# A change to a kernel

A Trainium2 kernel in Tile. Each change is traced through the code before it is run; then its result is given, and at the end why.

## The inputs

From the reference program:

~~~python
D_MODEL = 1024
BATCH = 1
SEQ = 2048
DEPTH = 1
DEC_BATCH = 8
DEC_SEQ = 16
PAST_LEN = 1024
CHUNK = 64
D_CONV = D_MODEL // 2
D_ATTN = D_MODEL - D_CONV
N_HEADS = 8
HEAD_DIM = D_ATTN // N_HEADS
CONV_WIDTH = 31
D_FF = -(-8 * D_MODEL // (3 * 256)) * 256
IN_COLS = 2 * D_CONV + 3 * D_ATTN + N_HEADS
Q_BLOCK = 128
EPS = 1e-6
NEG_INF = -1e30
kernel_name = 'hybrid_conformer_conv_fox_adaln_step'
_drawn_inputs = setup_inputs
def setup_inputs(seed: int = 0) -> dict:
    key = jax.random.key(seed)
    ks = jax.random.split(key, 24)
    def nrm(k, shape, scale):
        return jax.random.normal(k, shape, jnp.float32) * scale
    L = DEPTH
    return {
        'x_prompt': nrm(ks[0], (BATCH, SEQ, D_MODEL), 1.0),
        'x_sample': nrm(ks[1], (DEC_BATCH, DEC_SEQ, D_MODEL), 1.0),
        'cache_k': nrm(ks[2], (L, DEC_BATCH, PAST_LEN, N_HEADS, HEAD_DIM), 1.0),
        'cache_v': nrm(ks[3], (L, DEC_BATCH, PAST_LEN, N_HEADS, HEAD_DIM), 1.0),
        'cache_logf': jax.nn.log_sigmoid(2.0 + nrm(ks[4], (L, DEC_BATCH, PAST_LEN, N_HEADS), 1.0)),
        'state_conv': nrm(ks[5], (L, DEC_BATCH, CONV_WIDTH - 1, D_CONV), 0.5),
        'c_prompt': nrm(ks[6], (BATCH, D_MODEL), 1.0),
        'c_sample': nrm(ks[7], (DEC_BATCH, D_MODEL), 1.0),
        'w_ada': nrm(ks[8], (L, D_MODEL, 6 * D_MODEL), D_MODEL ** -0.5),
        'b_ada': nrm(ks[9], (L, 6 * D_MODEL), 0.02),
        'norm1_g': 1.0 + nrm(ks[10], (L, D_MODEL), 0.02),
        'w_in': nrm(ks[11], (L, D_MODEL, IN_COLS), D_MODEL ** -0.5),
        'b_f': 2.0 + nrm(ks[12], (L, N_HEADS), 0.5),
        'q_norm_g': 1.0 + nrm(ks[13], (L, N_HEADS, HEAD_DIM), 0.02),
        'k_norm_g': 1.0 + nrm(ks[14], (L, N_HEADS, HEAD_DIM), 0.02),
        'conv_w': nrm(ks[15], (L, CONV_WIDTH, D_CONV), CONV_WIDTH ** -0.5),
        'conv_b': nrm(ks[16], (L, D_CONV), 0.02),
        'conv_ln_g': 1.0 + nrm(ks[17], (L, D_CONV), 0.02),
        'conv_ln_b': nrm(ks[18], (L, D_CONV), 0.02),
        'w_out': nrm(ks[19], (L, D_MODEL, D_MODEL), D_MODEL ** -0.5),
        'norm2_g': 1.0 + nrm(ks[20], (L, D_MODEL), 0.02),
        'w_gate': nrm(ks[21], (L, D_MODEL, D_FF), D_MODEL ** -0.5),
        'w_up': nrm(ks[22], (L, D_MODEL, D_FF), D_MODEL ** -0.5),
        'w_down': nrm(ks[23], (L, D_FF, D_MODEL), D_FF ** -0.5),
    }
def setup_inputs(seed=0):
    import zlib
    import numpy as np
    out = dict(_drawn_inputs(seed))
    spreads = {}
    factors = {'norm1_g': 2.95,
     'q_norm_g': 8.0,
     'k_norm_g': 3.02,
     'conv_b': 6.087,
     'conv_ln_g': 8.0,
     'conv_ln_b': 8.0,
     'norm2_g': 4.48,
     'cache_logf': 2.792}
    for name, (base, spread) in spreads.items():
        noise = np.random.default_rng([zlib.crc32(name.encode()), seed]).standard_normal(out[name].shape)
        drawn = base * np.exp(spread * noise) if base else spread * noise
        out[name] = __import__('jax').numpy.asarray(drawn.astype(out[name].dtype))
    for name, factor in factors.items():
        out[name] = (out[name] * factor).astype(out[name].dtype)
    return out
~~~

## The kernel

This version passes the check below. Parts that the changes do not touch are left out, as marked.

~~~python
from contextlib import ExitStack, contextmanager
import concourse.bass as bass
import concourse.tile as tile
from concourse import mybir
F32 = mybir.dt.float32
F32R = mybir.dt.float32r
BF16 = mybir.dt.bfloat16
I32 = mybir.dt.int32
AF = mybir.ActivationFunctionType
ALU = mybir.AluOpType
AX = mybir.AxisListType
PSUM = bass.MemoryType.PSUM
DRAM = bass.MemoryType.DRAM
P = 128
D = 1024
CB = D // P
T = 2048
NTP = T // P
NT = NTP + 1
TT = NT * P
NS = 8
QS = 16
H = 8
HD = 64
NP = H // 2
PAST = 1024
DC = 512
CW = 31
HIST = CW - 1
FF = 2816
NF = FF // P
EPS = 1e-6
NEG = -1e30
NB = 384
BLOCKS1 = [(b, min(b + NB, TT)) for b in range(0, TT, NB)]
CHUNKS = [(0, 384), (384, 768), (768, 1152), (1152, 1536), (1536, 1920), (1920, 2048), (2048, 2176)]
HALVES = [(0, 368), (368, 736), (736, 1096), (1096, 1456), (1456, 1816), (1816, 2176)]
NW = 368
PAIRS = [(HALVES[i][0], HALVES[i][1] - HALVES[i][0]) for i in (0, 2, 4)]
KC = [(0, 4), (4, 8), (8, 11)]
QK_TAPS = 7.5
BANKS = {"u": 3, "cv": 2, "tr": 2, "ss": 1}
STEPS = [(p, qb) for p in range(NP) for qb in range(4)]
AHEAD = 32
LEAD = 48
FIRST = 2
BACK = 1.0
MAXIMA_BY, BACK_BY = 30, 100
PLAIN = {0: 0, 1: 1, 6: 3}
SUMS = {3: 0, 2: 1, 4: 2, 5: 3}
BANK8 = ("u", "cv", "tr", "u", "ss", "u", "cv", "tr")
OUT_ORDER = (4, 5, 6, 7, 0, 1, 2, 3)
AUX = 96
def f32(ap):
    return ap.bitcast(F32)
@contextmanager
def later(tc, by):
    tc.cur_priority += by
    try:
        yield
    finally:
        tc.cur_priority -= by
def weave(*items):
    live = [[g, max(1, n), 0] for g, n in items]
    while live:
        it = min(live, key=lambda x: (x[2] + 0.5) / x[1])
        try:
            next(it[0])
            it[2] += 1
        except StopIteration:
            live.remove(it)
def together(*gens):
    live = list(gens)
    while live:
        live = [g for g in live if next(g, 1) is None]
        if live:
            yield
def drain(gen):
    for _ in gen:
        pass
def newton_rsqrt(nc, y, t, v, steps, pin=lambda ins: None):
    for _ in range(steps):
        pin(nc.vector.scalar_tensor_tensor(t, y, -0.5, y, ALU.mult, ALU.mult))
        pin(nc.vector.tensor_tensor(t, t, v, ALU.mult))
        pin(nc.vector.scalar_tensor_tensor(y, t, 1.5, y, ALU.add, ALU.mult))
def rsqrt(nc, pool, v, tag):
    shape = list(v.shape)
    y = pool.tile(shape, F32, tag=tag + "y", name=tag + "y")
    t = pool.tile(shape, F32, tag=tag + "t", name=tag + "t")
    nc.vector.tensor_scalar(y.bitcast(I32), v.bitcast(I32), 1, None, ALU.arith_shift_right)
    nc.vector.tensor_scalar(y.bitcast(I32), y.bitcast(I32), -1, 0x5F3759DF, ALU.mult, ALU.add)
    newton_rsqrt(nc, y, t, v, 3)
    return y
def sample_view(ap):
    return ap.rearrange("p (s q) -> p s q", s=NS)
def per_stream(ap):
    return ap.unsqueeze(2).broadcast_to([P, NS, QS])
class Layer:
    def __init__(self, tc, a):
        self.tc, self.nc, self.a = tc, tc.nc, a
    def pool(self, name, bufs, **kw):
        return self.tc.tile_pool(name=name, bufs=bufs, reuse_waits="tile", **kw)
    def bank(self, tag, name, shape=(P, 512)):
        return self.ps.tile(list(shape), F32, tag=tag, name=name, bufs=BANKS[tag])
    def wide(self, name, dt=F32R, shape=(P, D)):
        return self.big.tile(list(shape), dt, tag="W", name=name)
    def pin(self, ins):
        if self.pinned is not None:
            self.after(ins, self.pinned)
        self.pinned = ins
    def tables(self, name, last):
        self.after(self.nc.scalar.preload_act_table_set(name), last)
    def after(self, ins, last):
        self.tc.add_manual_dep(
            ins.ins, last.ins.name,
            mybir.DependencyInfo(mybir.DependencyClass.NoSync, mybir.DependencyReason.DATA), reason="order")
    def run(self, stop=99):
# ... lines 118 to 120 left out
        with ExitStack() as ctx:
            d = self.dram = ctx.enter_context(tc.tile_pool(name="dram", bufs=1, space=DRAM))
# ... lines 123 to 126 left out
            self.h_d = d.tile([P, CB, 2, TT], F32, name="h_d")
            self.u_d = d.tile([P, 4, HIST + T], F32, name="u_d")
            self.y_d = d.tile([P, 4, TT], F32, name="y_d")
            self.q_d = d.tile([H, P, T], F32, name="q_d")
            self.k_d = d.tile([H, P + 2, T], F32, name="k_d")
            self.cat_d = d.tile([P, CB, TT], F32, name="cat_d")
            self.x1_d = d.tile([P, CB, TT], F32, name="x1_d")
            self.ht_d = d.tile([P, 3, 7, 4, NW], F32, name="ht_d")
            self.r_d = d.tile([len(HALVES), P, NW], F32, name="r_d")
            self.gt_d = d.tile([P, 3, 7, NF // 2, NW], F32, name="gt_d")
            self.sup_d = d.tile([NF, 4, P, 512], F32, name="sup_d")
            self.sdn_d = d.tile([3, 4, 4, P, 512], F32, name="sdn_d")
            self.bias_d = d.tile([4, NS * H, PAST // 4], F32, name="bias_d")
            self.biasn_d = d.tile([NS * H, QS], F32, name="biasn_d")
            self.qs_d = d.tile([P, NP, P], F32, name="qs_d")
            self.sum_d = d.tile([NP, 4, 4, 512], F32, name="sum_d")
            self.inv_d = d.tile([NP, 4, 2, 512], F32, name="inv_d")
# ... lines 144 to 160 left out
    def load_constants(self, later=False):
        nc, c, a = self.nc, self.cst, self.a
        def load(name, shape, pool=c):
            t = pool.tile(shape, F32, name=name)
            (nc.sync if later else nc.gpsimd).dma_start(t, a[name])
            return t
# ... lines 167 to 179 left out
        self.mod = [self.keep.tile([P, CB, 9], F32, name=f"mod{i}") for i in range(6)]
        self.logf = c.tile([P, NT, H], F32, name="logf")
        self.off = c.tile([P, 5, H], F32, name="off")
        self.ones = c.tile([P, P], F32, name="ones")
        nc.vector.memset(self.ones, 1.0)
        self.mean = c.tile([P, P], F32, name="mean")
        nc.vector.memset(self.mean, 1.0 / (32 * DC))
    def silu_c(self, sp):
        nc = self.nc
        cT = sp.tile([P, CB, 9], F32, name="cT", bufs=1)
        nc.sync.dma_start(cT, self.a["cT"])
        self.sT = self.cst.tile([P, CB, 32], F32, name="sT")
        nc.vector.memset(self.sT, 0.0)
        sg = sp.tile([P, CB, 9], F32, name="sgc", bufs=1)
        nc.scalar.activation(sg, cT, AF.Sigmoid)
        nc.vector.tensor_tensor(self.sT[:, :, 0:9], cT, sg, ALU.mult)
    def ada_load(self, i, c, ws):
        for v, w in zip(i, ws):
            self.nc.sync.dma_start(w, self.a["w_ada"][v * CB + c].rearrange("p k m -> p (k m)"))
        return ws
    def ada(self, i, c, ws, sp, pm):
# ... lines 201 to 206 left out
        m = sp.tile([P, 2 * P], F32, tag="mada", name="mada", bufs=1)
# ... lines 208 to 217 left out
    def ada_rest(self, sp):
        nc, a = self.nc, self.a
        for c in range(CB):
            pm = None
            for h in range(2):
                w = sp.tile([P, 4, 512], F32, tag="wa4", name="wa4", bufs=1)
# ... lines 224 to 230 left out
            m = sp.tile([P, 512], F32, tag="ma4", name="ma4", bufs=1)
# ... lines 232 to 241 left out
    def open_input(self):
        self.L, self.R, self.LC, self.RS = (ExitStack() for _ in range(4))
        self.cst = self.L.enter_context(self.pool(name="cst", bufs=1))
        self.lp = self.L.enter_context(self.pool(name="lp", bufs=1))
        self.cv = self.LC.enter_context(self.pool(name="conv", bufs=1))
        self.hp = self.R.enter_context(self.pool(name="hp", bufs=16, side="right"))
        self.stage = self.RS.enter_context(self.pool(name="stage", bufs=3, side="right"))
        self.nconv, self.conv, self.conv_done, self.credit, self.todo = 0, None, 0, 0, []
        self.lf_bank = "tr"
        self.uS = self.cv.tile([P, 4, NS, HIST + QS], F32, name="uS")
    def split(self, wp, c0, w, c, nm, lo_engine):
        nc = self.nc
        raw = self.stage.tile([P, D], F32, tag="st", name="wraw")
        nc.sync.dma_start(raw[:, :w], self.a["w_in"][c * P:(c + 1) * P, c0:c0 + w])
        hi, lo = ((wp.tile([P, w], F32R, name=f"{nm}{k}{c}") if wp else self.wide(f"{nm}{k}{c}")) for k in "hl")
        nc.scalar.activation(hi, raw[:, :w], AF.Copy)
        lo_engine.tensor_tensor(lo, raw[:, :w], f32(hi), ALU.subtract)
        return hi, lo
    def project_u_v(self, ctx):
# ... lines 261 to 266 left out
        def mm_u(pz, j, c, h, n):
            hi, lo = Wu[c]
            m = slice(j * P, (j + 1) * P)
            for k, (w, x) in enumerate(((hi, h[0]), (lo, h[0]), (hi, h[1]))):
                nc.tensor.matmul(pz[:, :n], w[:, m], x[:, :n], start=(c == 0 and k == 0), stop=(c == CB - 1 and k == 2))
        def gate(pa, pg, j, b0, b1):
            n, npr = b1 - b0, min(b1, T) - b0
            sg = sp.tile([P, NB], F32, tag="sg", name="sg")
            self.gated = nc.scalar.activation(sg[:, :n], pg[:, :n], AF.Sigmoid)
            u = sp.tile([P, NB], F32, tag="u", name="u")
            self.pin(nc.vector.tensor_tensor(u[:, :npr], pa[:, :npr], sg[:, :npr], ALU.mult))
            nc.sync.dma_start(self.u_d[:, j, HIST + b0:HIST + b0 + npr], u[:, :npr])
            if npr < n:
                self.pin(nc.vector.tensor_tensor(self.uS[:, j, :, HIST:], sample_view(pa[:, npr:n]), sample_view(sg[:, npr:n]), ALU.mult))
        def project_v(b0, b1, hs, done):
            for i, t in enumerate(range(b0 // P, b1 // P)):
                m = slice(i * P, (i + 1) * P)
                for half, (c0, c1) in enumerate(((0, 260), (260, 520))):
# ... lines 285 to 291 left out
                    v = sp.tile([P, 260], F32, tag="v", name="v")
# ... lines 293 to 300 left out
        def load(c):
            i = (0, 1)
            return self.ada_load(i, c, [self.wide("wada", F32) if c < 3 else ep.tile([P, D], F32, tag="wa", name="wada") for _ in i])
# ... lines 304 to 321 left out
        zero = sp.tile([P, 4, HIST], F32, tag="u", name="zero")
        nc.vector.memset(zero, 0.0)
        nc.sync.dma_start(self.u_d[:, :, 0:HIST], zero)
        bf = sp.tile([P, H], F32, name="bf", bufs=1)
# ... lines 326 to 336 left out
        for bi, (b0, b1) in enumerate(BLOCKS1):
# ... lines 338 to 347 left out
            if b1 == TT:
                self.Wqk = []
                for j in range(CB):
                    raw = stage.tile([P, D], F32, tag="st", name="wqraw")
# ... lines 352 to 365 left out
    def conv_state(self, xp):
        nc, a = self.nc, self.a
        raw = xp.tile([P, 4 * NS * HIST], F32, tag="st", name="straw")
        nc.sync.dma_start(raw, a["stT"])
        nc.gpsimd.tensor_copy(self.uS[:, :, :, 0:HIST].rearrange("p j s k -> p (j s) k"),
                              raw.rearrange("p (j k) -> p j k", k=HIST))
        out = xp.tile([P, 4 * NS, HIST], F32, tag="st", name="uout")
        nc.gpsimd.tensor_copy(out, self.uS[:, :, :, QS:].rearrange("p j s k -> p (j s) k"))
        nc.sync.dma_start(a["o_conv_s"], out.rearrange("p j k -> p (j k)"))
        nc.sync.dma_start(a["o_conv_p"], self.u_d[:, :, T:])
    def h_block(self, b0, b1, xp, sp, hp, ep=None):
# ... lines 377 to 379 left out
        ss = sp.tile([P, 4], F32, tag="ss", name="ss")
        for i in range(m):
            x = xp.tile([P, D], F32, tag="st", name="x") if xp else self.wide("x", F32)
# ... lines 383 to 385 left out
        r, t = (sp.tile([P, 4], F32, tag="rs" + k, name="rs" + k)[:, :m] for k in "yt")
# ... lines 387 to 396 left out
        for i in range(m):
            dg = sp.tile([P, P], F32, tag="dg", name="dg")
            nc.gpsimd.tensor_scalar(dg, self.ident, r[:, i:i + 1], 0.0, ALU.mult, ALU.add)
            nc.tensor.matmul(pr[:, i * P:(i + 1) * P], self.ones, dg, start=True, stop=True)
        R = sp.tile([P, NB], F32, tag="R", name="R")
        nc.scalar.copy(R[:, :n], pr[:, :n])
        yield
        for c in range(CB):
            hx = hp.tile([P, 2, NB], F32R, tag="hx", name="hx")
            hh, hl = hx[:, 0], hx[:, 1]
            h = (ep or hp).tile([P, NB], F32, tag="h", name="h", bufs=4 if ep else 3)
# ... lines 408 to 419 left out
    def project_q_k(self):
        tc, nc, a = self.tc, self.nc, self.a
        hp = self.hp
        W = self.Wqk
        raw = self.stage.tile([P, 4, P], F32, tag="st", name="constraw")
# ... lines 425 to 427 left out
        self.hsel = self.lp.tile([P, 2, P], F32R, name="hsel")
        nc.scalar.copy(self.hsel, raw[:, 0:2])
        self.masks = self.cst.tile([P, 3, P], F32R, name="masks")
# ... lines 431 to 436 left out
        def load(b0, b1):
            n = b1 - b0
            hs = []
            for c in range(CB):
                hx = hp.tile([P, 2, NB], F32R, tag="hx", name="hqx")
                nc.sync.dma_start(f32(hx[:, :, :n]), self.h_d[:, c, :, b0:b1])
                hs.append((hx[:, 0], hx[:, 1]))
            return hs
        def product(j, hs, n):
# ... lines 446 to 452 left out
            zs = zp.tile([P, NB], F32, tag="z", name="zs", bufs=13)
            nc.scalar.copy(zs[:, :n], z[:, :n])
            sq = zp.tile([P, NB], F32, tag="sq", name="sq", bufs=5)
            nc.scalar.activation(sq[:, :n], z[:, :n], AF.Square)
            return zs, sq
        def sums(ss, w, sqs, n):
            for g in range(NP):
                nc.tensor.matmul(ss[32 * g:32 * g + 32, :n], self.hsum[:, w, :], sqs[g][:, :n], start=(w == 0), stop=(w == 1),
                                 tile_position=(0, 32 * g))
        def finish(b0, b1, zs, ss, sqs, tag):
            n = b1 - b0
            sums(ss, 1, sqs, n)
            v = zp.tile([P, NB], F32, tag="v", name="rv", bufs=1)[:, :n]
            self.pin(nc.vector.tensor_scalar(v, ss[:, :n], 1.0 / HD, EPS, ALU.mult, ALU.add))
            y = zp.tile([P, NB], F32, tag="y", name="ry", bufs=1)[:, :n]
# ... lines 468 to 470 left out
            newton_rsqrt(nc, y, zp.tile([P, NB], F32, tag="t", name="rt", bufs=1)[:, :n], v, 1, self.pin)
            rh = zp.tile([P, NB], F32R, tag="rh", name="rh", bufs=1)[:, :n]
            nc.scalar.activation(rh, y, AF.Copy)
            yield
            X = zp.tile([P, NB], F32R, tag="X", name="X")
            self.pin(nc.vector.scalar_tensor_tensor(X[:, :n], f32(rh), self.himask[:, 0:1], y, ALU.mult, ALU.subtract))
            yield
            for g in range(NP):
                for w in range(2):
                    if w == 0 or 2 * n > 512:
                        bank, at = self.bank(tag, "R"), 0
                    R = bank[:, at:at + n]
# ... lines 483 to 485 left out
                    y = zp.tile([P, NB], F32, tag="qn", name="qn")
                    nc.vector.scalar_tensor_tensor(y[:, :n], zs[w][g][:, :n], self.gain[:, w, g:g + 1], R, ALU.mult, ALU.mult)
                    parts = zp.tile([P, 2, NB], F32R, tag="qp", name="qp")
# ... lines 489 to 523 left out
    def log_forget(self, t0, t1, sp):
# ... lines 525 to 527 left out
        e, d, z, r = (sp.tile([P, 32], F32, tag="lf" + i, name="lf" + i, bufs=1)[:, :n] for i in "edzr")
# ... lines 529 to 553 left out
        sums = sp.tile([P, 2, 4, H], F32, tag="lfs", name="lfs", bufs=1)
# ... lines 555 to 565 left out
        hi = sp.tile([P, 4, H], F32R, tag="lfh", name="lfh", bufs=1)
        parts = sp.tile([P, 2, 4, H], F32, tag="lfp", name="lfp", bufs=1)
# ... lines 568 to 573 left out
        ct = sp.tile([64, P], F32, tag="lft", name="lft", bufs=1)
        nc.scalar.copy(ct, pt[:64, :])
        for w in range(2):
            for i in range(4):
                r0 = (w * 4 + i) * H
                nc.sync.dma_start(self.k_d[:, P + w, (t0 + i) * P:(t0 + i + 1) * P], ct[r0:r0 + H, :])
    def parts(self, taps, done):
        self.conv_part(taps, done)
        for g in self.todo[:]:
            if next(g, 1):
                self.todo.remove(g)
    def conv_part(self, taps, done):
        self.credit = min(self.credit, 1) + taps
        while self.credit > 0:
            if self.conv is None:
                if self.nconv == len(CHUNKS) or CHUNKS[self.nconv][1] > done:
                    return
                self.conv = self.conv_taps(self.nconv)
                self.nconv += 1
            c0, c1 = CHUNKS[self.nconv - 1]
            self.credit -= (c1 - c0 + P) / (NB + P)
            if next(self.conv, 1):
                self.conv = None
    def conv_taps(self, ch):
# ... lines 598 to 601 left out
        for jp in range(2):
            js = slice(2 * jp, 2 * jp + 2)
            cu = cv.tile([P, 2, HIST + NB], F32, tag="cu", name="cu", bufs=3)
# ... lines 605 to 607 left out
            def shaped(ap):
                return ap[:, :n] if prompt else sample_view(ap[:, :n])
            if c1 <= 1920:
                acc = [shaped(self.bank("cv", "cv")) for _ in range(2)]
            else:
                at = cv.tile([P, 2, NB], F32, tag="ca", name="ca")
# ... lines 614 to 627 left out
    def conv_norm(self, ch, sp, bank, lane):
# ... lines 629 to 631 left out
        def tile(name, shape=(P, 256), k=""):
            return sp.tile(list(shape), F32, tag=name + lane + k, name=name)
# ... lines 634 to 637 left out
        def channel_mean(src):
            for j in range(4):
                self.pe(bank[32 * j:32 * j + 32, :n], self.ones[:, 0:32], src[j], start=True, stop=True, tile_position=(0, 32 * j))
            yield
            m = tile("cm")
            self.copy(m[:, :n], bank[:, :n])
            yield
            self.pe(bank[:, :n], self.mean, m[:, :n], start=True, stop=True)
            yield
# ... lines 647 to 681 left out
    def operands(self):
        nc, a = self.nc, self.a
        self.Z = [self.cst.tile([P, P], F32, name=f"Z_{i}") for i in range(2)]
        aux = {}
        for k, r, v in (("v", slice(AUX, AUX + 1), -1.0), ("t", slice(HD, HD + 2), 1.0)):
            aux[k] = self.lp.tile([P, P], F32, name="aux" + k)
            nc.gpsimd.memset(aux[k], 0.0)
            nc.gpsimd.memset(aux[k][r], v)
        def operand(name, k=None):
            t = self.wide(name, shape=(P, 2, 512))
            if k:
                nc.scalar.copy(t[HD:P].rearrange("r h (x c) -> r (h x) c", c=P), aux[k][HD:P].unsqueeze(1).broadcast_to([HD, 8, P]))
            return t
        self.K1, self.K2, self.Q2 = [None] * 6, [None] * 6, [None] * 4
# ... lines 696 to 698 left out
        self.M = [self.lp.tile([P, 8, 4], F32, name=f"M_{i}") for i in range(2)]
        self.maxima_of_all = self.score_maxima()
        yield from self.take(self.maxima_of_all, AHEAD)
    def attention(self, ctx):
        nc, a = self.nc, self.a
# ... lines 704 to 710 left out
        self.Vt = [self.akp.tile([P, 4, P], F32, name=f"V{i}") for i in range(5)]
        self.four = self.akp.tile([P, P], F32, name="four")
# ... lines 713 to 718 left out
        self.last_lane = None
        nback, done, units, scored = 226, 0, 0, AHEAD
        total = sum(8 * (qb + 1) for _, qb in STEPS)
        self.V = {}
        first = self.load(0)
        drain(first)
        for n, (p, qb) in enumerate(STEPS):
            parts = [(self.attend(p, qb, n), 8 * (qb + 1))]
            if n + 1 < len(STEPS):
                parts.append((self.load(n + 1), 4))
            if n == 0:
                parts.append((self.last_parts(), 12))
            if n + 1 == len(STEPS):
                parts.append((self.first_weights(), 16))
            units += 8 * (qb + 1)
            k = units + LEAD - scored
            parts.append((self.take(self.maxima_of_all, k, MAXIMA_BY), k))
            scored += k
            if n >= FIRST:
                k = int(nback * (units - quiet) / (total - quiet) / BACK) + 1 - done
                parts.append((self.take(back, k, BACK_BY), k))
                done += k
            else:
                quiet = units
            weave(*parts)
        drain(back)
        for g in range(NP):
            nc.sync.dma_start(self.cat_d[:, 4 + g, T:], self.catS[:, g].rearrange("p s q -> p (s q)"))
    def take(self, gen, k, by=0):
        for _ in range(k):
            with later(self.tc, by):
                end = next(gen, 1)
            if end:
                return
            yield
    def first_weights(self):
        for _ in range(7):
            yield
        for c in OUT_ORDER[:4]:
            self.Wout[c] = hi, lo = self.wide("woh"), self.wide("wol")
            for i in range(2):
                t = slice(512 * i, 512 * i + 512)
                raw = self.awk.tile([P, 512], F32, tag="raw", name="raw")
                self.nc.sync.dma_start(raw, self.a["w_out"][c * P:(c + 1) * P, t])
                self.parts_of(hi[:, t], lo[:, t], raw, self.nc.vector)
                yield
    def last_parts(self):
        while self.todo:
            self.parts(0, TT)
            yield
    def background(self):
# ... lines 770 to 773 left out
        with self.pool(name="cn", bufs=1) as cn:
            def lane(i):
                for ch in range(i, 9, 2):
                    while ch >= 6 and self.conv_done < TT:
                        yield
                    yield from self.conv_norm(ch, cn, halves[i], str(i))
# ... lines 780 to 789 left out
    def keys(self, p):
        nc = self.nc
        K1, K2s = [], []
        for kb in range(4):
            t = slice(kb * 512, kb * 512 + 512)
            K2 = self.K2[(4 * p + kb) % 6]
            rows = self.k_d[2 * p:2 * p + 2, :, t].rearrange("h r t -> r h t")
# ... lines 797 to 802 left out
    def load(self, n):
        nc = self.nc
        p, qb = STEPS[n]
        yield
        t = slice(qb * 512, qb * 512 + 512)
        Q1 = self.awk.tile([P, 2, 512], F32R, tag="Q1", name="Q1")
        nc.sync.dma_start(f32(Q1), self.q_d[2 * p:2 * p + 2, :, t].rearrange("h r t -> r h t"))
        self.Q1[n] = Q1
        v = self.Vt[n % 5]
        nc.sync.dma_start(v, self.a["o_v"][t].rearrange("(t p) e -> p t e", p=P)[:, :, p * P:(p + 1) * P])
        self.V.setdefault(p, []).append(v)
    def score_maxima(self):
        nc = self.nc
        self.mx, self.nscore, self.last_product = [], 0, None
        spread = None
        for n, (p, qb) in enumerate(STEPS):
# ... lines 819 to 823 left out
            if n < 2:
                nc.gpsimd.memset(Z, 0.0)
            t = slice(qb * 512, qb * 512 + 512)
            nc.sync.dma_start(f32(Q2[0:HD]), self.q_d[2 * p:2 * p + 2, 0:HD, t].rearrange("h r t -> r h t"))
            for i in range(8):
                h, j = i // 4, i % 4
                for kb in range(qb + 1):
                    diag = kb == qb
                    w = (j + 1) * P if diag else 512
                    mx = self.bank("cv", "mx")
                    self.mx.append(nc.tensor.matmul(mx[:, :w], Q2[0:AUX, h, j * P:(j + 1) * P], K2[kb][0:AUX, h, :w], start=True, stop=not diag))
                    if self.last_product:
                        self.after(self.mx[-1], self.last_product)
                    if diag:
                        nc.tensor.matmul(mx[:, w - P:w], self.masks[:, 2], self.masks[:, 0], start=False, stop=True)
                    self.last_max = nc.vector.tensor_reduce(M[:, i, kb:kb + 1], mx[:, :w], AX.X, ALU.max)
                    if spread and i * (qb + 1) + kb == 3:
                        self.spread_maxima(*spread)
                    yield 0
# ... lines 843 to 845 left out
    def spread_maxima(self, Z, Q2):
        nc, r = self.nc, slice(AUX, AUX + 8)
        pz = self.bank("cv", "pz", (P, P))
        nc.tensor.transpose(pz, Z, self.ident)
        m = self.lp.tile([P, P], F32R, tag="mrow", name="mrow", bufs=1)
        nc.vector.tensor_copy(m[r], pz[r])
        for i in range(8):
            nc.sync.dma_start(f32(Q2[AUX:AUX + 1, i // 4, i % 4 * P:(i % 4 + 1) * P]), f32(m[AUX + i:AUX + i + 1]))
    def attend(self, p, qb, n):
# ... lines 855 to 857 left out
        nkt = 4 * qb + 4
        z, held, acc, started = [], [], [], set()
        def add_up(terms, last=False):
            if not started:
                z.append(self.bank("tr", "sm"))
            behind = self.last_product
            for i, (g, o, x) in enumerate(terms):
                self.last_product = nc.tensor.matmul(z[1][32 * g:32 * g + 32, o:], self.ones[:, 0:32], x[:, o:], start=(g not in started),
                                                     stop=last and g not in [t[0] for t in terms[i + 1:]], tile_position=(0, 32 * g))
                self.after(self.last_product, behind)
                started.add(g)
        def values(kt, off, es):
            if kt == 0:
                z.append(self.bank("tr", "pv"))
            for h in range(2):
                product = nc.tensor.matmul(z[0][HD * h:HD * h + HD, off:], V[kt // 4][:, kt % 4, HD * h:HD * h + HD], es[h][:, off:],
                                           start=(kt == 0), stop=(kt == nkt - 1), tile_position=(0, HD * h))
                if h == 0:
                    self.after(product, self.last_s)
            self.last_product = product
            d = kt - 4 * qb
            if d < 0:
                if kt == 0:
                    held.extend(es)
                elif kt == 1:
                    acc.extend(wk.tile([P, 512], F32, tag="acc", name="sums", bufs=4) for h in range(2))
                if kt:
                    self.last_add = nc.gpsimd.tensor_tensor(acc[0], es[0], acc[0] if kt > 1 else held[0], ALU.add)
                    self.late(nc.vector.tensor_tensor, self.last_max)(acc[1], es[1], acc[1] if kt > 1 else held[1], ALU.add)
                return
            if d == 0:
                held[:] = [(h, 0, x) for h, x in enumerate(acc)]
            part = 2 * (d % 3 == 0 if qb else 0)
            held.extend((part + h, off, es[h]) for h in range(2))
            if d == 3:
                zc = wk.tile([P, 512], F32, tag="zc", name="zc")
                self.last_exp = nc.scalar.copy(zc, z[0])
                add_up(held, True)
                self.end_of_step(p, qb, zc, z[1])
            elif d == 1:
                n = 4 if qb else 2
                add_up(held[:n])
                del held[:n]
        for kt in range(nkt):
            off = max(0, kt - 4 * qb) * P
            kb, sl = kt // 4, slice(kt % 4 * P, kt % 4 * P + P)
            diag = kt >= 4 * qb
            es = []
            for h in range(2):
                s = self.bank("u", "s")
                first = nc.tensor.matmul(s[:, off:], K1[kb][:, h, sl], Q1[:, h, off:], start=True, stop=False)
                at = min(self.nscore + min(16 + 4 * self.nscore // 9, 42), len(self.mx) - 1)
                self.after(first, self.mx[at])
                if self.last_product:
                    self.after(first, self.last_product)
                self.nscore += 1
                self.last_s = nc.tensor.matmul(s[:, off:], K2[kb][:, h, sl], Q2[:, h, off:], start=False, stop=not diag)
                if diag:
                    self.last_s = nc.tensor.matmul(s[:, off:off + P], self.masks[:, 2], self.masks[:, 1], start=False, stop=True)
                e = wk.tile([P, 512], F32, tag="e", name="e", bufs=14)
                self.last_piece = nc.scalar.activation(e[:, off:], s[:, off:], AF.Exp)
                es.append(e)
                if h:
                    self.waiting.append((values, kt, off, es))
                    if len(self.waiting) > 2:
                        self.next_values()
                while self.due and self.nscore >= self.due[0][0]:
                    self.due.pop(0)[1]()
                yield
        if n + 1 == len(STEPS):
            while self.waiting:
                self.next_values()
    def next_values(self):
        values, *x = self.waiting.pop(0)
        values(*x)
    def end_of_step(self, p, qb, zc, sums):
        nc, wk = self.nc, self.awk
        parts = 2 if qb else 1
        r = slice(0, 64 * parts)
        sm = wk.tile([P, 512], F32, tag="sm", name="sm", bufs=1)
        self.last_exp = nc.scalar.copy(sm[r], sums[r])
        cat = self.cat_d[:, 4 + p, qb * 512:(qb + 1) * 512]
        R = wk.tile([P, 512], F32, tag="R", name="aR", bufs=1)
        if (p, qb) == STEPS[-1]:
            spread = self.bank("ss", "R")
            nc.tensor.matmul(spread, self.four, sm, start=True, stop=True)
            nc.vector.reciprocal(R, spread)
            nc.vector.tensor_tensor(zc, zc, R, ALU.mult)
            nc.gpsimd.dma_start(cat, zc)
            return
        for i in range(2 * parts):
            nc.sync.dma_start(self.sum_d[p, qb, i:i + 1], sm[32 * i:32 * i + 1])
        w = wk.tile([P, 2, 2, 4], F32, tag="inv", name="inv")
        def load():
            nc.sync.dma_start(w[:, 0:parts], self.sum_d[p, qb, 0:2 * parts].rearrange("(k h) (a c) -> a k h c", h=2, c=4))
        def invert():
            if qb:
                self.after(nc.vector.tensor_tensor(w[:, 0], w[:, 0], w[:, 1], ALU.add), self.last_max)
            self.after(nc.vector.reciprocal(w[:, 0], w[:, 0]), self.last_max)
            nc.sync.dma_start(self.inv_d[p, qb].rearrange("h (a c) -> a h c", c=4), w[:, 0])
        def back():
            for h in range(2):
                nc.sync.dma_start(R[HD * h:HD * h + HD], self.inv_d[p, qb, h:h + 1].broadcast_to([HD, 512]))
        def divide():
            self.after(nc.vector.tensor_tensor(zc, zc, R, ALU.mult), self.last_max)
            nc.sync.dma_start(cat, zc)
        self.due += [(self.nscore + k, f) for k, f in ((3, load), (8, invert), (13, back), (20, divide))]
    def late(self, op, last):
        def issue(*args, **kw):
            ins = op(*args, **kw)
            self.after(ins, last)
            return ins
        return issue
    def in_turn(self, ins):
        if self.last_lane:
            self.after(ins, self.last_lane)
        self.last_lane = ins
        return ins
    def pe(self, *args, **kw):
        return self.in_turn(self.late(self.nc.tensor.matmul, self.last_s)(*args, **kw))
    def flip(self, *args):
        return self.in_turn(self.late(self.nc.tensor.transpose, self.last_s)(*args))
    def act(self, *args, **kw):
        return self.late(self.nc.scalar.activation, self.last_piece)(*args, **kw)
    def copy(self, *args):
        return self.late(self.nc.scalar.copy, self.last_piece)(*args)
    def dve(self, name, *args, **kw):
        return self.late(getattr(self.nc.vector, name), self.last_max)(*args, **kw)
    def gp(self, *args):
        return self.late(self.nc.gpsimd.tensor_tensor, self.last_add)(*args)
    def sample_setup(self, bank):
        nc, a, sm = self.nc, self.a, self.smp
        self.Qbd = sm.tile([P, NP, NS, 2, QS], F32, name="Qbd")
        bias = sm.tile([P, PAST + NP * QS], F32, tag="S", name="bias", bufs=2)
        self.maskS = sm.tile([P, QS], F32, name="maskS")
        self.catS = sm.tile([P, NP, NS, QS], F32, name="catS")
        lf = self.smc.tile([P, 8, NS * H], F32, tag="kc", name="lfc", bufs=3)
        nc.sync.dma_start(lf, a["clfT"])
        tri = sm.tile([P, P], F32, tag="ob", name="tri2")
        nc.sync.dma_start(tri, a["tri_s"])
        sel = sm.tile([P, NS + QS], F32, name="sel")
        nc.sync.dma_start(sel, a["sel"])
        nc.sync.dma_start(self.maskS, a["maskS"])
        qS = sm.tile([P, PAST + NP * QS], F32, tag="S", name="qS", bufs=2)[:, :NP * P].rearrange("p (g t) -> p g t", g=NP)
        nc.sync.dma_start(qS, self.qs_d)
        self.En = sm.tile([32, NP, 32], F32, name="En")
        nc.gpsimd.memset(self.En, 0.0)
        self.fold = sm.tile([P, 32], F32, name="fold")
# ... lines 1006 to 1012 left out
        for h in range(2):
            o = slice(HD * h, HD * h + HD)
            nc.vector.tensor_copy(self.Qbd[o, :, :, h, :], qS[o].rearrange("p g (s q) -> p g s q", s=NS))
            yield
# ... lines 1017 to 1021 left out
        suf = sm.tile([P, 8], F32, name="suf")
# ... lines 1023 to 1035 left out
        lm = sm.tile([P, NS, H], F32, name="lm")
# ... lines 1037 to 1053 left out
    def next_keys(self, i):
        if i < 2 * NS:
            kt = self.smc.tile([P, NP, 512], F32, tag="kc", name="kc", bufs=3)
            self.nc.sync.dma_start(kt, self.a["kcT"][i // 2, :, :, i % 2 * 512:i % 2 * 512 + 512])
            self.kc.append(kt)
    def next_bias(self, b):
        if b < NS:
            S = self.smp.tile([P, PAST + NP * QS], F32, tag="S", name="S", bufs=2)
# ... lines 1062 to 1070 left out
            kS = self.smp.tile([P, NP, QS], F32, tag="kS", name="kS", bufs=2)
            self.nc.sync.dma_start(kS, self.a["o_k"][:, :, T + b * QS:T + (b + 1) * QS].rearrange("g p t -> p g t"))
            self.S.append((S, kS))
    def next_values_of(self, b):
        if b < NS:
            vs = []
            for c in range(2):
                v = self.smc.tile([P, 4, DC], F32, tag="vc", name="vc")
                self.nc.sync.dma_start(v, self.a["vc"][b, c * 512:c * 512 + 512].rearrange("(t p) e -> p t e", p=P))
                vs.append(v)
            vn = self.smp.tile([QS, DC], F32, tag="vn", name="vn")
            self.nc.sync.dma_start(vn, self.a["o_v"][T + b * QS:T + (b + 1) * QS, :])
            self.vs = vs, vn
# ... lines 1084 to 1087 left out
        def q(g):
            return self.Qbd[:, g, b].rearrange("p h q -> p (h q)")
# ... lines 1090 to 1111 left out
    def sample_values(self, b, bank):
        sm = self.smp
        S, Sn = self.scored
        vs, vn = self.vs
        mx = sm.tile([P, NP, 5], F32, tag="mx", name="mx")
        nm = sm.tile([P, NP], F32, tag="nm", name="nm")
        rs = sm.tile([P, NP], F32, tag="rsx", name="rsx")
        self.dve("tensor_reduce", mx[:, :, 0], S[:, :PAST].rearrange("p (g k) -> p g k", g=NP), AX.X, ALU.max)
        self.dve("tensor_reduce", mx[:32, :, 4], Sn, AX.X, ALU.max)
        for j in range(1, 4):
            self.dve("tensor_copy", mx[:32, :, j], mx[32 * j:32 * j + 32, :, 0])
        self.dve("tensor_reduce", nm[:32], mx[:32], AX.X, ALU.max, negate=True)
        for j in range(1, 4):
            self.dve("tensor_copy", nm[32 * j:32 * j + 32], nm[:32])
# ... lines 1126 to 1134 left out
        rn = sm.tile([32, NP], F32, tag="rn", name="rn")
        parts = sm.tile([P, NP, 32], F32, tag="ob", name="parts")
        self.dve("tensor_reduce", rn, self.En[:, :, :QS], AX.X, ALU.add)
        self.dve("tensor_tensor", rs[:32], rs[:32], rn, ALU.add)
        self.gp(parts, self.fold.unsqueeze(1).broadcast_to([P, NP, 32]), rs.unsqueeze(2).broadcast_to([P, NP, 32]), ALU.mult)
        ST = sm.tile([P, NP, 8, 32], F32, tag="ST", name="ST")
        EnT = sm.tile([32, NP, 32], F32, tag="EnT", name="EnT")
# ... lines 1142 to 1146 left out
        for kt in range(9):
            for g in range(NP):
                r = slice(32 * g, 32 * g + 32)
                e = slice(g * P, (g + 1) * P)
                lhs, rhs = (ST[:, g, kt], vs[kt // 4][:, kt % 4, e]) if kt < 8 else (EnT[:QS, g], vn[:, e])
                self.pe(o[r, :], lhs, rhs, start=(kt == 0), stop=(kt == 8), tile_position=(0, 32 * g))
        self.pe(den, parts.rearrange("p g r -> p (g r)"), self.ones[:, 0:1], start=True, stop=True)
        self.next_values_of(b + 1)
        yield
        ob = sm.tile([P, P], F32, tag="ob", name="ob")
        rd = sm.tile([P, 1], F32, tag="rd", name="rd")
# ... lines 1158 to 1166 left out
    def out_projection(self, stop):
        self.L.close()
        with ExitStack() as c0:
            self.rings(c0)
            with ExitStack() as c1:
                self.project_out(c1)
            self.LB.close()
            self.grow(c0)
            with ExitStack() as c1:
                self.ffn_up(c1)
            with ExitStack() as c1:
                self.ffn_down(c1)
    def accumulators(self):
        return [self.bank(t, "acc") for t in ("u", "u", "u", "cv", "cv", "tr", "tr", "ss")]
    def accumulate(self, acc, terms, n, first, last):
        for j, z in enumerate(acc):
            m = slice(j * P, (j + 1) * P)
            for i, (hi, lo, yh, yl) in enumerate(terms):
                for k, (w, y) in enumerate(((hi, yh), (lo, yh), (hi, yl))):
                    self.nc.tensor.matmul(z[:, :n], w[:, m], y, start=(first and i == 0 and k == 0),
                                          stop=(last and i == len(terms) - 1 and k == 2))
    def scaled_add(self, z, v, j, x, b0, b1):
        nc = self.nc
        n, npr = b1 - b0, min(b1, T) - b0
        m = self.mod[v][:, j, :]
        nc.vector.scalar_tensor_tensor(x[:, :npr], z[:, :npr], m[:, 0:1], x[:, :npr], ALU.mult, ALU.add)
        if npr < n:
            zv, xv = sample_view(z[:, npr:n]), sample_view(x[:, npr:n])
            nc.vector.tensor_tensor(zv, zv, per_stream(m[:, 1:9]), ALU.mult)
            nc.vector.tensor_tensor(xv, xv, zv, ALU.add)
    def parts_of(self, hi, lo, raw, engine):
        copy = self.nc.scalar.activation(hi, raw, AF.Copy)
        engine.tensor_tensor(lo, raw, f32(hi), ALU.subtract)
        return copy
    def split_rows(self, hi, lo, src, ring, tag):
        for i in range(2):
            t = slice(512 * i, 512 * i + 512)
            raw = ring.tile([P, 512], F32, tag=tag, name="raw")
            self.queued(self.nc.sync.dma_start(raw, src[:, t]))
            self.parts_of(hi[:, t], lo[:, t], raw, self.nc.vector)
    def queued(self, ins):
        if self.last_load is not None:
            self.after(ins, self.last_load)
        self.last_load = ins
    def project_out(self, ctx):
# ... lines 1212 to 1215 left out
        W = self.Wout
        pending, first = None, []
        for bi, (b0, b1) in enumerate(HALVES):
# ... lines 1219 to 1221 left out
            for i, c in enumerate(OUT_ORDER):
# ... lines 1223 to 1225 left out
                raw = cp.tile([P, NW], F32, tag="cr", name="cr", bufs=4)[:, :n]
                hl = cp.tile([P, NW], F32R, tag="cl", name="cl")[:, :n]
                hh = cp.tile([P, NW], F32R, tag="ch", name="ch")[:, :n]
# ... lines 1229 to 1240 left out
            ssum = sp.tile([P, NW], F32, tag="ssum", name="ssum", bufs=2)
            for j in range(CB):
                x = sp.tile([P, NW], F32, tag="x", name="xo", bufs=20)
# ... lines 1244 to 1251 left out
                else:
                    sq = sp.tile([P, NW], F32, tag="sq", name="sqo", bufs=2)
# ... lines 1254 to 1266 left out
    def root(self, ssum, n, sp, out):
# ... lines 1268 to 1272 left out
        v, r, t = (sp.tile([P, 4], F32, tag=k, name="o" + k)[:m] for k in "vrt")
# ... lines 1274 to 1277 left out
        dg = [sp.tile([P, NW // 4], F32, tag="dg", name="odg", bufs=4)[:m, :m] for _ in range(4)]
# ... lines 1279 to 1284 left out
        R = sp.tile([P, NW], F32, tag="R", name="oR", bufs=2)
# ... lines 1286 to 1288 left out
    def norm(self, p, pool, x1, R):
        nc = self.nc
        b, n = PAIRS[p]
        for k in range(CB // 2):
# ... lines 1293 to 1308 left out
            t2 = pool.tile([P, NW], F32, tag="t2", name="ot2", bufs=1)
            self.right_sides(self.ht_d[:, p], k, n, *xs, xs[0], t2, xs[1])
            yield
    def norms(self, pool):
        nc = self.nc
        for p in range(1, len(PAIRS)):
            b, n = PAIRS[p]
            R = []
            for h in range(2):
                s = pool.tile([P, NW], F32, tag="ns", name="ns", bufs=1)
# ... lines 1319 to 1321 left out
            def x1(j, h):
                x = pool.tile([P, NW], F32, tag="nx", name="nx", bufs=4)
                nc.sync.dma_start(x[:, :n], self.x1_d[:, j, b + h * n:b + h * n + n])
                return x
            yield from self.norm(p, pool, x1, R)
            self.normed += 1
    def right_sides(self, dst, k, n, b11, b21, b12, b22, t1, t2, t4):
        nc = self.nc
        for q, t, x, y in ((3, t1, b12, b11), (5, b22, None, None), (4, b12, b22, b12), (2, t2, b22, t1), (6, t4, b21, t2)):
            if x is not None:
                nc.vector.tensor_tensor(t[:, :n], x[:, :n], y[:, :n], ALU.subtract)
            nc.sync.dma_start(dst[:, q, k, :n], t[:, :n])
    def rings(self, ctx):
# ... lines 1335 to 1339 left out
        self.spread = ones, mean, ident = [cp.tile([P, k], F32, name=f"sp{i}") for i, k in enumerate((P, 2, P))]
# ... lines 1341 to 1349 left out
    def grow(self, ctx):
        for k, n, side in (("W", 4, "right"), ("T", 16, "right"), ("R", 3, None), ("T", 5, None)):
            self.slots(ctx, k, n, side)
    def slots(self, ctx, kind, n, side=None):
        pool = ctx.enter_context(self.pool(name=f"{kind}{len(self.ring[kind])}", bufs=1, **({"side": side} if side else {})))
        self.ring[kind] += [(pool, f"{kind}{len(self.ring[kind]) + i}") for i in range(n)]
    def slot(self, kind):
        pool, tag = self.ring[kind][self.count[kind] % len(self.ring[kind])]
        self.count[kind] += 1
        shape, dt = {"T": ([P, 2, NW], F32R), "W": ([P, 2, 512], F32R), "R": ([P, 512], F32)}[kind]
        return pool.tile(shape, dt, tag=tag, name="r" + kind)
    def pump(self):
        for k, made, gen in (("W", self.W, self.next_w), ("T", self.T, self.next_t)):
            while len(made) < self.used[k] + len(self.ring[k]) and next(gen, None):
                pass
    def rights(self):
        for src, n in ((self.ht_d, 4), (self.gt_d, NF // 2)):
            for p, (_, w) in enumerate(PAIRS):
                while p >= self.normed:
                    yield 0
                for q in range(7):
                    for k in range(n):
                        raw = self.tr.tile([P, NW], F32, tag="raw", name="traw")[:, :w]
# ... lines 1373 to 1377 left out
    def load_w(self, src):
        t = self.slot("R")[:, :src.shape[-1]]
        load = self.nc.sync.dma_start(t, src)
        if self.last_load is not None:
            self.after(load, self.last_load)
        return t
    def sums(self, S, src, A, q):
        nc = self.nc
        def get(i):
            if i not in A:
                A[i] = self.load_w(src[i])
            return A[i]
        def put(q, x, y, op):
            t = self.slot("R")[:, :src[0].shape[-1]]
            nc.vector.tensor_tensor(t, x, y, op)
            nc.sync.dma_start(S[SUMS[q]], t)
            A["S", q] = t
# ... lines 1395 to 1404 left out
    def up_quarters(self, f):
        return ([self.a[nm][f][:, 4 * h:4 * h + 4].rearrange("p c m -> p (c m)") for nm in ("w_gate", "w_up") for h in range(2)],
                [self.sup_d[f, i] for i in range(4)])
    def down_quarters(self, j, c):
        k0, k1 = KC[c]
        return ([self.a["w_down"][h, m][:, k0:k1].rearrange("p c m -> p (c m)") for m in (j, 4 + j) for h in range(2)],
                [self.sdn_d[c, j, i][:, :(k1 - k0) * P] for i in range(4)])
    def weights(self):
        def split(raw):
            t = self.slot("W")
            w = raw.shape[-1]
            self.parts_of(t[:, 0, :w], t[:, 1, :w], raw, self.nc.vector)
            self.W.append(t)
        def kept(A, S, q):
            return self.load_w(A[PLAIN[q]] if q in PLAIN else S[SUMS[q]])
        for p in range(len(PAIRS)):
            for f in range(0, NF, 2):
                Q = [(*self.up_quarters(f + u), {}) for u in range(2)]
# ... lines 1423 to 1432 left out
    def down_sums(self):
        for c in range(len(KC)):
            for j in range(4):
                A, S = self.down_quarters(j, c)
                held = {}
                for q in SUMS:
                    if q != 3:
                        self.sums(S, A, held, q)
                yield
    def product(self, p, n, at, evac, last):
# ... lines 1443 to 1446 left out
        for k in range(n):
            W = self.W[self.used["W"] + k // 4]
# ... lines 1449 to 1457 left out
    def ffn_up(self, ctx):
# ... lines 1459 to 1461 left out
        def tile(k, w, bufs):
            return sp.tile([P, NW], F32, tag="e" + k, name="e" + k, bufs=bufs)[:, :w]
# ... lines 1464 to 1490 left out
        at = 0
        for p, (_, w) in enumerate(PAIRS):
            for f in range(0, NF, 2):
                E = [{}, {}]
# ... lines 1495 to 1506 left out
        self.at = at
    def ffn_down(self, ctx):
        nc, a = self.nc, self.a
        sp = ctx.enter_context(self.pool(name="dsp", bufs=4))
        add = nc.vector.tensor_tensor
        def tile(k, w, bufs=4):
            return sp.tile([P, NW], F32, tag="d" + k, name="d" + k, bufs=bufs)[:, :w]
        def out(p, m, half, z):
            b, w = PAIRS[p]
            b += half * w
            x = tile("x", w, 6)
            nc.sync.dma_start(x, self.x1_d[:, m, b:b + w])
            self.scaled_add(z, 5, m, x, b, b + w)
            nc.sync.dma_start(a["y"][:, m, b:b + w], x)
# ... lines 1521 to 1546 left out
        for p, (_, w) in enumerate(PAIRS):
            E = [{} for _ in range(4)]
# ... lines 1549 to 1552 left out
TCK = {"schedule_with_timeline_sim": True}
_OUTS = {
# ... lines 1555 to 1560 left out
    def c(x):
        return np.ascontiguousarray(x)
# ... lines 1563 to 1565 left out
    def cols(w):
        return c(w.reshape(CB, P, -1, P).transpose(2, 1, 0, 3))
# ... lines 1568 to 1608 left out
def host_outputs(r):
    import numpy as np
    y = r["y"].transpose(2, 1, 0).reshape(TT, D)
    k = r["o_k"].reshape(H, HD, TT).transpose(2, 0, 1)
    v = r["o_v"].reshape(TT, H, HD)
    f = r["o_f"].transpose(1, 0, 2).reshape(TT, H)
    cp = r["o_conv_p"].transpose(2, 1, 0).reshape(1, 1, HIST, DC)
    cs = r["o_conv_s"].reshape(P, 4, NS, HIST).transpose(2, 3, 1, 0).reshape(1, NS, HIST, DC)
    out = (y[:T].reshape(1, T, D), y[T:].reshape(NS, QS, D),
           k[:T].reshape(1, 1, T, H, HD), v[:T].reshape(1, 1, T, H, HD), f[:T].reshape(1, 1, T, H), cp,
           k[T:].reshape(1, NS, QS, H, HD), v[T:].reshape(1, NS, QS, H, HD), f[T:].reshape(1, NS, QS, H), cs)
    return tuple(np.ascontiguousarray(o) for o in out)
def kernel(**inputs):
    import concourse.bacc as _bacc
    from concourse.bass_utils import run_bass_kernel_spmd as _run
    nc = _bacc.Bacc("TRN2", target_bir_lowering=False, num_devices=1)
    arrays = host_layout(inputs)
    aps = {n: nc.dram_tensor(n, v.shape, mybir.dt.from_np(v.dtype), kind="ExternalInput").ap() for n, v in arrays.items()}
    for n, shape in _OUTS.items():
        aps[n] = nc.dram_tensor(n, shape, F32, kind="ExternalOutput").ap()
    with tile.TileContext(nc, **TCK) as tc:
        Layer(tc, aps).run()
    r = _run(nc, [arrays], core_ids=[0])
    return host_outputs(r.results[0])
~~~

## The check

Each version is built for the chip and then run in the instruction-level simulator with its race detector on. The run must end, and the outputs must be finite and agree with the reference within bounds. A version can fail by a data race, a semaphore race, a deadlock, NaN or inf, wrong values, a read of memory that it has not written, or a refusal by the build. The simulator fills memory that was never written with NaN and refuses most reads of bytes that still belong to an earlier tile. Tile gives a tile its slot at its first write; tiles of one tag take their slots in the order in which the code first writes them, while other ready work may be reordered; a deadlock over slots is found when the kernel is built.

## Change 1, to the kernel above

~~~diff
--- before.py
+++ after.py
@@ -887,7 +887,7 @@
                 return
             if d == 0:
                 held[:] = [(h, 0, x) for h, x in enumerate(acc)]
-            part = 2 * (d % 3 == 0 if qb else 0)
+            part = 2 * (d != 1 if qb else d % 2)
             held.extend((part + h, off, es[h]) for h in range(2))
             if d == 3:
                 zc = wk.tile([P, 512], F32, tag="zc", name="zc")
@@ -895,9 +895,8 @@
                 add_up(held, True)
                 self.end_of_step(p, qb, zc, z[1])
             elif d == 1:
-                n = 4 if qb else 2
-                add_up(held[:n])
-                del held[:n]
+                add_up(held[:4])
+                del held[:4]
         for kt in range(nkt):
             off = max(0, kt - 4 * qb) * P
             kb, sl = kt // 4, slice(kt % 4 * P, kt % 4 * P + P)
@@ -906,7 +905,7 @@
             for h in range(2):
                 s = self.bank("u", "s")
                 first = nc.tensor.matmul(s[:, off:], K1[kb][:, h, sl], Q1[:, h, off:], start=True, stop=False)
-                at = min(self.nscore + min(16 + 4 * self.nscore // 9, 42), len(self.mx) - 1)
+                at = min(self.nscore + AHEAD + min(self.nscore // 5, 10), len(self.mx) - 1)
                 self.after(first, self.mx[at])
                 if self.last_product:
                     self.after(first, self.last_product)
@@ -932,10 +931,8 @@
         values(*x)
     def end_of_step(self, p, qb, zc, sums):
         nc, wk = self.nc, self.awk
-        parts = 2 if qb else 1
-        r = slice(0, 64 * parts)
         sm = wk.tile([P, 512], F32, tag="sm", name="sm", bufs=1)
-        self.last_exp = nc.scalar.copy(sm[r], sums[r])
+        self.last_exp = nc.scalar.copy(sm, sums)
         cat = self.cat_d[:, 4 + p, qb * 512:(qb + 1) * 512]
         R = wk.tile([P, 512], F32, tag="R", name="aR", bufs=1)
         if (p, qb) == STEPS[-1]:
@@ -945,14 +942,13 @@
             nc.vector.tensor_tensor(zc, zc, R, ALU.mult)
             nc.gpsimd.dma_start(cat, zc)
             return
-        for i in range(2 * parts):
+        for i in range(4):
             nc.sync.dma_start(self.sum_d[p, qb, i:i + 1], sm[32 * i:32 * i + 1])
         w = wk.tile([P, 2, 2, 4], F32, tag="inv", name="inv")
         def load():
-            nc.sync.dma_start(w[:, 0:parts], self.sum_d[p, qb, 0:2 * parts].rearrange("(k h) (a c) -> a k h c", h=2, c=4))
+            nc.sync.dma_start(w, self.sum_d[p, qb].rearrange("(k h) (a c) -> a k h c", h=2, c=4))
         def invert():
-            if qb:
-                self.after(nc.vector.tensor_tensor(w[:, 0], w[:, 0], w[:, 1], ALU.add), self.last_max)
+            self.after(nc.vector.tensor_tensor(w[:, 0], w[:, 0], w[:, 1], ALU.add), self.last_max)
             self.after(nc.vector.reciprocal(w[:, 0], w[:, 0]), self.last_max)
             nc.sync.dma_start(self.inv_d[p, qb].rearrange("h (a c) -> a h c", c=4), w[:, 0])
         def back():
~~~

### Trace

1. The hunks in order.
- Hunk 1, `values`: `part` now picks other quadrants `g` of the PSUM bank `z[1]` (tag "tr", name "sm") for the diagonal terms.
- Hunk 2: the flush at `d == 1` always takes four terms.
- Hunk 3: the index `at` into `self.mx` for the ordering edge on `first`.
- Hunk 4, `end_of_step`: the ScalarE copy reads all 128 partitions of `sums` into `sm`, also for qb = 0.
- Hunk 5: four stores to `sum_d`, a full load into `w` (tag "inv"), and the add is made unconditional.

2. Terms for qb = 0, with nkt = 4 and d = kt. `acc` is empty, so `held[:] = []` at d = 0. `part = 2 * (d % 2)` gives 0, 2, 0, 2, and `off` is 0, 128, 256, 384.
- d = 0 appends (0,0,e), (1,0,e).
- d = 1 appends (2,128,e), (3,128,e), and `add_up(held[:4])` issues all four.
- d = 2 appends (0,256), (1,256).
- d = 3 appends (2,384), (3,384), and `add_up(held, True)` issues these four.

3. The writes are `z[1][32 * g:32 * g + 32, o:]` with `start=(g not in started)`. Quadrants 0 and 1 start at o = 0 and cover columns 0..511. Quadrants 2 and 3 start at o = 128 and cover columns 128..511, and their second matmul covers 384..511. Does anything write `z[1][64:128, 0:128]` when qb = 0? `add_up` is the only writer of the "sm" tile, and no term with g = 2 or 3 has o = 0. The Trainium skill, PSUM — Partial Sum Buffer, states that `first_mm` clears the written bits over the bank and quadrants and leaves the data of unaddressed bytes as it was. Those 64 partitions × 128 columns are never written under this tile.

4. Who reads that region? The old code used `r = slice(0, 64 * parts)` with parts = 1 for qb = 0, so it read partitions 0..63 only. The new line `nc.scalar.copy(sm, sums)` reads [128, 512], which includes `[64:128, 0:128]`. The first step is STEPS[0] = (0, 0). Its `values` calls are queued in `self.waiting` and run when the length exceeds 2: kt 0 and kt 1 run inside step 0, kt 2 and kt 3 inside step 1. So the copy is traced early in step 1, and again for n = 4, 8 and 12 early in the step that follows each.

5. What does the region hold at that read? The tag "tr" has `BANKS["tr"] = 2` slots. Step 0 allocates "pv" and then "sm", so "sm" lands on one of two banks. `self.lf_bank = "tr"` shows the tag in use in the input phase; the other early users of the tag sit in lines left out and are not guessed at. At n = 4 the case is fully printed: the two slots were held in step 3 by "pv" (partitions 0..127, columns 0..511) and by "sm" with qb = 3 (all four quadrants started at o = 0, see step 6), so the bytes belong to an earlier tile. At n = 0 the bytes either belong to an earlier tile or were never written. In both cases the copy reads memory that this tile has not written, and it does so on every schedule. If it were let through, the stale values would pass through `sum_d` rows 2 and 3, `w[:, 1]` and the add into the denominators of queries 0..127.

6. Terms for qb ≥ 1. `part = 2 * (d != 1)` gives 2, 0, 2, 2.
- d = 0: held is (0,0,acc0), (1,0,acc1), (2,0,e), (3,0,e).
- d = 1 appends (0,128), (1,128); the flush takes the first four, as `n = 4` did before. All four quadrants start at o = 0 and cover 512 columns.
- d = 2 appends (2,256), (3,256); d = 3 appends (2,384), (3,384).
- The last `add_up` has six terms with g = 0, 1, 2, 3, 2, 3.
`stop` is true when g does not recur later: terms 0, 1, 4 and 5. Each quadrant gets one start and one stop. Head h goes to g = h or 2 + h, and `w[:, 0] + w[:, 1]` adds rows (k h) with k = 0, 1, so the total per head is unchanged. For the final step (3, 3), `self.four` multiplies the whole `sm`, written in full. This branch is sound.

7. Lifetimes of "e" tiles (bufs = 14) for qb ≥ 1. The d = 1 terms are held until d = 3 as before, and the d = 2 terms also as before, so the count of live tiles does not grow. For qb = 0 the old `n = 2` left the d = 1 terms waiting; now they are released at d = 1, which lowers the pressure on the slots.

8. The index `at`. New values: nscore 0 gives 32 (old 16), nscore 30 gives 30+32+6 = 68 (old 30+29 = 59), nscore 50 gives 92 (old 50+38 = 88), and from nscore 59 both give nscore + 42. The clamp `len(self.mx) - 1` keeps the index valid; `operands` has traced AHEAD = 32 maxima, so the first edge goes to mx[31] or mx[32]. Can the edge close a cycle? Every edge points to an instruction already traced, and the ordering edge added to each `mx` matmul goes to `self.last_product` as it stood when traced, which is earlier still. The mx matmuls read Q2 and K2 ring tiles; K2 uses `(4 * p + kb) % 6`, and the changed range (nscore below 59) lies within p = 0 and reaches at most mx[100], into p = 1, a lead no larger than the 42 the later steps use. The "cv" slots of the maxima are released by the DVE reduces, which depend on no later score. The Q2 assignment is in lines left out of score_maxima. The printed lines show no cycle.

9. The DMA side. `sum_d` has shape [NP, 4, 4, 512], so i = 0..3 is in bounds, and `sm[32 * i:32 * i + 1]` reads partitions 0, 32, 64, 96. The load fills `w` [128, 2, 2, 4] from (k h) = 4 rows × (a c) = 128 × 4 = 512 columns, the same access that qb ≥ 1 used. The add reads `w[:, 0]` and `w[:, 1]`, both starting at partition 0 and both written by that load. Tile tracks the stores and the load through the DRAM tile `sum_d`. Only the content of rows 2 and 3, columns 0..127, is bad for qb = 0.

10. Weighing. The fault certain on every schedule is the ScalarE copy of the whole "sm" bank for qb = 0, which reads partitions 64..127, columns 0..127 that no matmul of this tile wrote. It comes after a build that should succeed, since steps 7 and 8 found no slot or ordering cycle. The "tr" slots are reused throughout, so the simulator should refuse the read as bytes of an earlier tile. The forecast is a failure by a read of unwritten or stale memory.

Verdict before the run: it reads memory that it has not written, or goes out of bounds (chance of passing: 3 in 100).

### Result

The version read memory that it had not written, or went out of bounds.

~~~text
RuntimeError: Attempt to read data for psum tensor sm_7294 (id: 297) accessed memory that's potentially conflicting with
  - R_7090 (line 104, 
~~~

## Trying a fix

Steps 3 to 5 found it: sm_7294 is the "sm" bank, and R_7090 an earlier holder, made at line 104, the return in `bank`, likely by `finish`. The message is cut after that. The repair to try supplies zeros for those bytes and keeps four quadrants; `end_of_step` can.

~~~diff
--- before.py
+++ after.py
@@ -933,5 +933,10 @@
         nc, wk = self.nc, self.awk
         sm = wk.tile([P, 512], F32, tag="sm", name="sm", bufs=1)
-        self.last_exp = nc.scalar.copy(sm, sums)
+        if qb:
+            self.last_exp = nc.scalar.copy(sm, sums)
+        else:
+            nc.scalar.copy(sm[0:HD], sums[0:HD])
+            nc.gpsimd.memset(sm[HD:P, 0:P], 0.0)
+            self.last_exp = nc.scalar.copy(sm[HD:P, P:], sums[HD:P, P:])
         cat = self.cat_d[:, 4 + p, qb * 512:(qb + 1) * 512]
         R = wk.tile([P, 512], F32, tag="R", name="aR", bufs=1)
~~~

For qb = 0 the two copies read only bytes that the matmuls wrote, and the memset fills the rest of `sm` in SBUF, so rows 2 and 3 of `sum_d` add zero for queries 0 to 127. The tile "sm" has one slot, and after the first step the memset waits for the previous step's stores. New risks are the extra GpSimd write taking the slot early and the moved score edges of hunk 3, whose lead stays within 42. Both look safe. Chance of passing: 87 in 100.

The patched version passed the check.

The pass confirms that, with `sm[HD:P, 0:P]` set to zero and the two copies kept off the unwritten bytes, no other fault shows in the simulator; the patched version was not run on a chip. The patch cures the fault and keeps the four quadrants. It gives up the single copy for qb = 0, which becomes two copies and a memset. `finish` as the maker of `R_7090` remains a guess at left-out lines. Hunk 3 was not tested alone.

## Why change 1 failed

The rule that refuses the read is the simulator's: it refuses most reads of bytes that still belong to an earlier tile, this copy's among them. The Trainium skill, PSUM — Partial Sum Buffer, states that a starting matmul clears bits and leaves unaddressed data in place. Before the change, qb = 0 used only quadrants 0 and 1, both started at column 0, and `r = slice(0, 64 * parts)` kept the copy to them.

A chip would be harmed too (not run): the stale values would be added into the softmax denominators of queries 0..127.

The trace in hindsight. Step 3 decided it, finding `z[1][64:128, 0:128]` unwritten for qb = 0, and step 4 found the read. Steps 6 and 7 hold: at qb = 0 the old `n = 2` released only the d = 0 terms, and the new flush releases the four terms of d = 0 and d = 1. Steps 5 and 8 rested partly on left-out lines. The result settles step 5's doubt: the bytes belonged to an earlier tile. The patched version keeps the new `at`, which settles step 8 for the build and the simulator.

To carry over. When a change moves accumulation terms to other PSUM quadrants or widens the copy out of the bank, list for every branch the columns that each quadrant's matmuls write. Compare that with the region the copy reads, since a starting matmul leaves unaddressed columns holding old data.
